# A change to a kernel

A Trainium2 kernel in Tile. Each change is traced through the code before it is run; then its result is given, and at the end why.

## The inputs

From the reference program:

~~~python
D_MODEL = 2048
BATCH = 1
SEQ = 256
DEPTH = 1
DEC_BATCH = 8
DEC_SEQ = 4
PAST_LEN = 1024
PAGE_SIZE = 128
MIX_DIM = D_MODEL
CONV_DIM = MIX_DIM // 2
ATTN_DIM = MIX_DIM - CONV_DIM
HEAD_DIM = 128
N_HEADS = ATTN_DIM // HEAD_DIM
CONV_W = 3
D_FF = 256 * ((8 * D_MODEL // 3 + 255) // 256)
PLE_DIM = 256
Q_BLOCK = 128
N_IN = 3 * CONV_DIM + 3 * ATTN_DIM + N_HEADS
EPS = 1e-6
SCALE = HEAD_DIM ** -0.5
kernel_name = "hymba_fox_shortconv_macaron_step"
_drawn_inputs = setup_inputs
def setup_inputs(seed: int = 0) -> dict:
    key = jax.random.key(seed)
    ks = jax.random.split(key, 32)
    n_pages = PAST_LEN // PAGE_SIZE
    n_used = DEC_BATCH * n_pages
    n_pool = n_used + max(1, n_used // 4)
    nrm = jax.random.normal
    f32 = jnp.float32
    page_table = jax.random.permutation(ks[0], n_pool)[:n_used].reshape(DEC_BATCH, n_pages).astype(jnp.int32)
    def gain(k, n):
        return 1.0 + 0.05 * nrm(k, (DEPTH, n), f32)
    return {
        "x_prompt": nrm(ks[1], (BATCH, SEQ, D_MODEL), f32),
        "x_sample": nrm(ks[2], (DEC_BATCH, DEC_SEQ, D_MODEL), f32),
        "p_prompt": nrm(ks[3], (DEPTH, BATCH, SEQ, PLE_DIM), f32),
        "p_sample": nrm(ks[4], (DEPTH, DEC_BATCH, DEC_SEQ, PLE_DIM), f32),
        "cache_k": nrm(ks[5], (DEPTH, n_pool, PAGE_SIZE, N_HEADS, HEAD_DIM), f32),
        "cache_v": nrm(ks[6], (DEPTH, n_pool, PAGE_SIZE, N_HEADS, HEAD_DIM), f32),
        "cache_logf": jax.nn.log_sigmoid(2.0 + nrm(ks[7], (DEPTH, n_pool, PAGE_SIZE, N_HEADS), f32)),
        "state_conv": nrm(ks[8], (DEPTH, DEC_BATCH, CONV_W - 1, CONV_DIM), f32),
        "page_table": page_table,
        "norm_ffn1": gain(ks[9], D_MODEL),
        "w_ffn1_gate": nrm(ks[10], (DEPTH, D_MODEL, D_FF), f32) * D_MODEL ** -0.5,
        "w_ffn1_up": nrm(ks[11], (DEPTH, D_MODEL, D_FF), f32) * D_MODEL ** -0.5,
        "w_ffn1_down": nrm(ks[12], (DEPTH, D_FF, D_MODEL), f32) * D_FF ** -0.5,
        "norm_mix": gain(ks[13], D_MODEL),
        "w_in": nrm(ks[14], (DEPTH, D_MODEL, N_IN), f32) * D_MODEL ** -0.5,
        "b_f": 2.0 + 0.5 * nrm(ks[15], (DEPTH, N_HEADS), f32),
        "conv_w": nrm(ks[16], (DEPTH, CONV_W, CONV_DIM), f32) * CONV_W ** -0.5,
        "norm_conv_out": gain(ks[17], CONV_DIM),
        "norm_attn_out": gain(ks[18], ATTN_DIM),
        "w_out": nrm(ks[19], (DEPTH, MIX_DIM, D_MODEL), f32) * MIX_DIM ** -0.5,
        "norm_ffn2": gain(ks[20], D_MODEL),
        "w_ffn2_gate": nrm(ks[21], (DEPTH, D_MODEL, D_FF), f32) * D_MODEL ** -0.5,
        "w_ffn2_up": nrm(ks[22], (DEPTH, D_MODEL, D_FF), f32) * D_MODEL ** -0.5,
        "w_ffn2_down": nrm(ks[23], (DEPTH, D_FF, D_MODEL), f32) * D_FF ** -0.5,
        "norm_ple": gain(ks[24], D_MODEL),
        "w_ple_gate": nrm(ks[25], (DEPTH, D_MODEL, D_MODEL), f32) * D_MODEL ** -0.5,
        "w_ple_proj": nrm(ks[26], (DEPTH, PLE_DIM, D_MODEL), f32) * PLE_DIM ** -0.5,
        "norm_final": 1.0 + 0.05 * nrm(ks[27], (D_MODEL,), f32),
    }
def setup_inputs(seed=0):
    import zlib
    import numpy as np
    out = dict(_drawn_inputs(seed))
    spreads = {}
    factors = {'norm_ffn2': 4.126, 'norm_ple': 8.0}
    for name, (base, spread) in spreads.items():
        noise = np.random.default_rng([zlib.crc32(name.encode()), seed]).standard_normal(out[name].shape)
        drawn = base * np.exp(spread * noise) if base else spread * noise
        out[name] = __import__('jax').numpy.asarray(drawn.astype(out[name].dtype))
    for name, factor in factors.items():
        out[name] = (out[name] * factor).astype(out[name].dtype)
    return out
~~~

## The kernel

This version passes the check below. Parts that the changes do not touch are left out, as marked.

~~~python
from contextlib import ExitStack
import numpy as np
import concourse.bass as bass
import concourse.tile as tile
from concourse import mybir
F32 = mybir.dt.float32
F32R = mybir.dt.float32r
I32 = mybir.dt.int32
AF = mybir.ActivationFunctionType
ALU = mybir.AluOpType
AX = mybir.AxisListType
PSUM = bass.MemoryType.PSUM
DRAM = bass.MemoryType.DRAM
P = 128
D = 2048
KT = D // P
SEQ = 256
DB = 8
DT = 4
NS = DB * DT
NT = SEQ + NS
DFF = 5632
NH = 8
CB = 8
PAGES = 8
PLE = 256
EPS = 1e-6
SCALE = P ** -0.5
NEG = -1e30
UE = 2 + SEQ + DB * 6
# ... lines 31 to 36 stand in the diff
    b, h, t = rows // 32, rows % 32 // 4, rows % 4
    parts = []
    def put(name, a):
        a = np.asarray(a, np.float32)
        full = np.zeros((P, a.shape[1]), np.float32)
        full[: a.shape[0]] = a
        at = sum(x.shape[1] for x in parts)
        CONST_COLS[name] = (a.shape[0], at, at + a.shape[1])
# ... lines 45 to 47 left out
    put("meancol", np.full((P, 1), 1.0 / D))
# ... lines 49 to 57 left out
    pb, pg = np.arange(64) // PAGES, np.arange(64) % PAGES
# ... lines 59 to 62 left out
def build(nc, tc, ctx, A, O):
    def pool(name, bufs=1, to=ctx, **k):
        return to.enter_context(tc.tile_pool(name=name, bufs=bufs, reuse_waits="tile", **k))
    v, s, g, pe, sy = nc.vector, nc.scalar, nc.gpsimd, nc.tensor, nc.sync
    cst = pool("cst")
    xp = pool("xp")
    rawp = pool("rawp", RAW)
    wsp = pool("wsp", HALVES)
    drp = pool("drp", space=DRAM)
    ps = pool("ps", 1, space=PSUM)
    def bank(tag, bufs):
# ... lines 74 to 80 stand in the diff
        n = names[spare["at"] % len(names)]
        return bank(n, dict(spare["tags"])[n])
    cols = A["consts"].shape[1]
    C = cst.tile([P, cols], F32, name="consts")
    h = cst.tile([P, KT, NT], F32, name="h")
    def const(name):
        r, a, b = CONST_COLS[name]
        return C[:r, a:b]
    ident = const("ident")
    gT = cst.tile([P, 120], F32, name="gT")
    G = {}
    def load_gains(names, at, eng):
        rows = sum(A[n].shape[0] for n in names) // P
        t = W["xs" if at == 0 else "f1"][0].tile([rows, P], F32, name=f"gn{at}", bufs=1)
        r = 0
        for name in names:
            n = A[name].shape[0] // P
            d = eng.dma_start(t[r:r + n, :], A[name].rearrange("(k p) -> k p", p=P))
            if eng is sy:
                tc.keep_in_program_order(d)
            G[name] = at + r
            r += n
        return t, at
    def turn_gains(t, at):
# ... lines 105 to 107 left out
        v.tensor_copy(gT[:, at:at + r], b[:, :r])
    def gain(name, k):
        a = G[name] + k
        return gT[:, a:a + 1]
    bf = cst.tile([NH, 1], F32, name="bf")
    wf = cst.tile([P, KT, NH], F32, name="wf")
    pidx = cst.tile([64, 1], I32, name="pidx")
    ptb = cst.tile([P, 64], I32, name="ptb")
    idx = cst.tile([P, 64], I32, name="idx")
    def small_loads():
        for to, src in ((bf, A["b_f"].rearrange("(h o) -> h o", o=1)),
                        (wf, A["w_in"][:, 6144:6152].rearrange("(k p) c -> p k c", p=P)),
                        (pidx, A["page_table"].rearrange("b (g o) -> (b g) o", o=1)),
                        (ptb, A["page_table"].rearrange("b g -> (b g)").partition_broadcast(P))):
            tc.keep_in_program_order(sy.dma_start(to, src))
        v.tensor_scalar(idx, ptb, float(P), const("iota"), ALU.mult, ALU.add)
    rs = cst.tile([P, NT], F32, name="rs")
    acc = cst.tile([P, NT], F32, name="acc")
    acc2 = cst.tile([P, NT], F32, name="acc2")
    ones = const("ones")
    diag = cst.tile([P, NT], F32, name="diag")
    n0, n1, n2 = (cst.tile([P, 3], F32, name=f"n{i}") for i in range(3))
    v.memset(n0, 1.0)
    def inv_rms(squares, width):
        m = ktbank()
        for j in range(2):
            pe.matmul(m[:, j:j + 1], squares[:, j * P:j * P + P], const("meancol"), start=True, stop=True)
        pe.matmul(m[:NS, 2:3], squares[:, SEQ:], const("meancol"), start=True, stop=True)
        v.tensor_scalar(n0[:, 0:2], m[:, 0:2], float(D // width), EPS, ALU.mult, ALU.add)
        v.tensor_scalar(n0[:NS, 2:3], m[:NS, 2:3], float(D // width), EPS, ALU.mult, ALU.add)
        s.activation(n1, n0, AF.Sqrt)
        v.reciprocal(n2, n1)
        v.scalar_tensor_tensor(n1, n2, -0.5, n0, ALU.mult, ALU.mult)
        v.tensor_tensor(n1, n1, n2, ALU.mult)
        v.scalar_tensor_tensor(n2, n1, 1.5, n2, ALU.add, ALU.mult)
        return n2
# ... lines 144 to 150 stand in the diff
        for j, n in enumerate((P, P, NS)):
            c = slice(j * P, j * P + n)
            v.tensor_scalar(diag[:n, c], ident[:n, :n], r[:n, j:j + 1], None, ALU.mult)
            pe.matmul(b[:, c], ones[:n, :P], diag[:n, c], start=True, stop=True)
        v.tensor_copy(out, b[:, :NT])
    def split(hi, lo, x, gcol):
        s.activation(hi, x, AF.Copy, scale=gcol)
        v.scalar_tensor_tensor(lo, x, gcol, hi.bitcast(F32), ALU.mult, ALU.subtract)
    X = {}
    def new_x():
        X["hi"] = xp.tile([P, KT, NT], F32R, name="xh", tag="xh")
        X["lo"] = xp.tile([P, KT, NT], F32R, name="xl", tag="xl")
    def make_x(k, gname, work):
        split(X["hi"][:, k, :], X["lo"][:, k, :], h[:, k, :], gain(gname, k))
        squares(k, work)
    def squares(k, work):
        if k == 0:
            s.activation(acc, h[:, k, :], AF.Square)
        else:
            sq = work.tile([P, NT], F32, name="sq", tag="sq", bufs=2)
            s.activation(sq, h[:, k, :], AF.Square)
            (v if k >= KT - 2 else g).tensor_tensor(acc, acc, sq, ALU.add)
    steps = []
    items = []
    state = dict(loaded=0, split=0, used=0, halves_used=0, chunk=0)
    def load_upto(n):
        while state["loaded"] < min(n, len(items)):
            it = items[state["loaded"]]
            if it["kind"] == "w":
                t = rawp.tile([P, it["nk"], 256], F32, name="wraw", tag="raw")
                d = sy.dma_start(t, it["src"].rearrange("(k p) c -> p k c", p=P))
                if state["used"] < 24:
                    tc.keep_in_program_order(d)
            else:
                t = rawp.tile([P, NH * P], F32, name="page", tag="raw")
                g.indirect_dma_start(out=t, out_offset=None, in_=it["src"],
# ... lines 187 to 190 left out
    def split_upto(n):
        while state["split"] < min(n, len(halves)):
# ... lines 193 to 198 left out
            s.activation(hi, x, AF.Copy)
            v.tensor_tensor(lo, x, hi.bitcast(F32), ALU.subtract)
            it["parts"][j] = (hi, lo)
            state["split"] += 1
    def weight(src, k0, nk, c0):
# ... lines 204 to 210 stand in the diff
        for ci, ks in enumerate(chunks):
# ... lines 212 to 218 stand in the diff
                for b in range(2):
                    o = st["ps"][b][:, :NT]
                    for j, k in enumerate(ks):
                        hi, lo = it["parts"][j // 2 * 2]
                        w = slice(b * P, b * P + P)
                        xh, xl = act(k_of(k))
                        f = ci == 0 and j == 0
                        l = last and j == len(ks) - 1
                        pe.matmul(o, hi[:, j % 2, w], xh, start=f, stop=False)
                        pe.matmul(o, hi[:, j % 2, w], xl, start=False, stop=False)
                        pe.matmul(o, lo[:, j % 2, w], xh, start=False, stop=l)
# ... lines 230 to 236 stand in the diff
            out.append(([it], fn))
        return out
    def run_steps():
        for its, _ in steps:
            items.extend(its)
            for it in its:
                if it["kind"] == "w":
                    halves.extend((it, j) for j in range(0, it["nk"], 2))
        for its, fn in steps:
# ... lines 246 to 248 left out
    def do(fn):
        steps.append(([], fn))
    deferred = []
    def defer(fn, chunks=1):
        deferred.append((state["chunk"] + chunks, fn))
    def run_deferred(force=False):
        due = [d for d in deferred if force or d[0] <= state["chunk"]]
        for d in due:
            deferred.remove(d)
        for _, fn in due:
# ... lines 259 to 265 stand in the diff
        for gi, grp in enumerate(groups):
            def start():
                H["hi"] = work().tile([P, 8, NT], F32R, name="hh", tag="hh", bufs=2)
                H["lo"] = work().tile([P, 8, NT], F32R, name="hl", tag="hl", bufs=2)
            do(start)
            for pi, pr in enumerate(grp):
                sg = {}
                def gate(b, o, sg=sg):
                    w = work()
                    t = w.tile([P, NT], F32, name="tg", tag="tg", bufs=2)
                    v.tensor_tensor(t, o, rs, ALU.mult)
                    u = w.tile([P, NT], F32, name="sg", tag="sg", bufs=2)
                    s.activation(u, t, AF.Silu)
                    r = w.tile([P, NT], F32, name="sr", tag="sr", bufs=3)
                    g.tensor_tensor(r, u, rs, ALU.mult)
                    sg[b] = r
                def up(b, o, sg=sg, pi=pi):
                    t = work().tile([P, NT], F32, name="hd", tag="hd", bufs=2)
                    v.tensor_tensor(t, o, sg[b], ALU.mult)
# ... lines 285 to 291 stand in the diff
            lastg = gi == len(groups) - 1
            for ob in range(KT // 2):
                def down(b, o, ob=ob, lastg=lastg):
                    k = 2 * ob + b
                    v.scalar_tensor_tensor(h[:, k, :], o, 0.5, h[:, k, :], ALU.mult, ALU.add)
                    if lastg:
                        if k == 0:
                            new_x()
# ... lines 300 to 306 stand in the diff
        W[name] = (pool(name, to=st, side=side), st)
    def closed(name):
        W.pop(name)[1].close()
    def x_load(c):
        xs = W["xs"][0]
        cs = slice(c * 256, c * 256 + 256)
        xa = xs.tile([P, 2, 256], F32, name="xa", tag="xa", bufs=8)
        xb = xs.tile([NS, 256], F32, name="xb", tag="xb", bufs=8)
        tc.keep_in_program_order(sy.dma_start(xa, A["x_prompt"][:, cs].rearrange("(j p) c -> p j c", p=P)))
        tc.keep_in_program_order(sy.dma_start(xb, A["x_sample"][:, cs]))
        return xa, xb
    def x_turn(k):
        xa, xb = xin[k // 2]
        w = slice(k % 2 * P, k % 2 * P + P)
# ... lines 321 to 325 left out
        split(X["hi"][:, k, :], X["lo"][:, k, :], h[:, k, :], gain("norm_ffn1", k))
    def x_squares(c):
        for k in range(4 * c, 4 * c + 4):
            squares(k, W["xs"][0])
# ... lines 330 to 336 stand in the diff
            x_turn(k)
    def first(i, c):
        run = steps[i][1]
        def fn():
            if c == 0:
                turns(0)
            if c < 3:
                defer(lambda: turns(c + 1), 1)
            if c == 3:
                x_squares(3)
                norm_scale(rs, acc, D, 1)
            run()
            if c < 3:
                x_squares(c)
        steps[i] = (steps[i][0], fn)
    for c in range(4):
        first(2 + c, c)
    def later_loads():
        t = load_gains(["norm_mix", "norm_ffn2", "norm_ple", "norm_final", "norm_conv_out", "norm_attn_out", "conv_w"], 16, sy)
        small_loads()
        defer(lambda: turn_gains(*t), 20)
    steps.insert(14, ([], lambda: closed("xs")))
    steps.insert(60, ([], later_loads))
    warm = cst.tile([P, 1], F32, name="warm")
    v.memset(warm, 1.0)
    s.activation(warm, warm, AF.Sqrt)
    a, b = CONST_COLS["ident"][1:]
    s.dma_start(C[:, a:b], A["consts"][:, a:b])
    g1 = load_gains(["norm_ffn1"], 0, s)
    for its, _ in steps[2:6]:
        items.extend(its)
# ... lines 368 to 373 left out
    tc.keep_in_program_order(sy.dma_start(C[:, b:], A["consts"][:, b:]))
    turn_gains(*g1)
    M = {}
    q, k_, za, zc = [None] * NH, [None] * NH, [None] * NH, [None] * CB
    def ttile(i, dt, name):
        return W["tq"][0].tile([P, NT], dt, name=name, tag=f"t{i}")
# ... lines 380 to 407 left out
        s.activation(e, a, AF.Exp, scale=-1.0)
# ... lines 409 to 422 left out
    def f_past():
# ... lines 424 to 485 left out
    def qk_evac(dst, base, scale, name):
        def fn(i):
            def evac(b, o):
                hh = 2 * i + b
                t = ttile(base + hh, F32, name)
                if scale is None:
                    v.tensor_tensor(t, o, rs, ALU.mult)
                else:
                    v.scalar_tensor_tensor(t, o, scale, rs, ALU.mult, ALU.mult)
                dst[hh] = t
            return evac
        return fn
    def natural(dst_prompt, dst_sample, src):
        t = ktbank()
        pe.transpose(t[:, 0:P], src[:, 0:P], ident)
        pe.transpose(t[:, P:2 * P], src[:, P:2 * P], ident)
        pe.transpose(t[:NS, 2 * P:3 * P], src[:, SEQ:], ident)
        v.tensor_copy(dst_prompt, t[:, :2 * P].rearrange("p (j c) -> p j c", c=P))
        v.tensor_copy(dst_sample, t[:NS, 2 * P:3 * P])
    def k_out(i):
        kp = W["kp"][0]
        kn = kp.tile([P, 2, 256], F32, name="kn", tag="kn", bufs=2)
        ks = kp.tile([NS, 256], F32, name="kns", tag="kns", bufs=2)
        for b in range(2):
            natural(kn[:, :, b * P:b * P + P], ks[:, b * P:b * P + P], k_[2 * i + b])
        c = slice(i * 256, i * 256 + 256)
        g.dma_start(O["k_prompt"][:, c].rearrange("(j p) c -> p j c", p=P), kn)
        g.dma_start(O["k_sample"][:, c], ks)
# ... lines 514 to 520 stand in the diff
                natural(M["vn"][:, :, c], M["vs"][:, c], t)
                if b == 1:
                    c = slice(i * 256, i * 256 + 256)
                    g.dma_start(O["v_prompt"][:, c].rearrange("(j p) c -> p j c", p=P), M["vn"][:, :, c])
                    g.dma_start(O["v_sample"][:, c], M["vs"][:, c])
            defer(out)
        return evac
    def qpad(gi):
        M.setdefault("qp", {})
        for b in range(4):
            t = W["tq"][0].tile([P, NH, 32], F32, name=f"qp{gi}{b}", tag=f"t{24 + 4 * gi + b}")
            g.memset(t, 0.0)
            M["qp"][gi, b] = t
        for hh in range(NH):
# ... lines 535 to 537 left out
    def wide(slot, name):
        return W["mix"][0].tile([P, 9 * P], F32, name=name, tag=f"wide{slot}")
    def fb_load(gi):
        t = wide("ac"[gi], f"Fb{gi}")
        g.dma_start(t[:, :PAGES * P], bass.AP(tensor=FS.tensor, offset=FS.offset + gi * 4 * NH * PAGES * P,
                                              ap=[[PAGES * P, 32], [0, 4], [1, PAGES * P]]))
        M["Fb", gi] = t
        M["s", gi] = wide("ba"[gi], f"s{gi}")[:, :PAGES * P + NS]
    def k_round(gi, r):
        its = [page(A["cache_k"], (4 * gi + b) * PAGES + r) for b in range(4)]
        def fn():
            sc = bank("sc", 1)
            kTs = {}
            def turn(hh):
                t = ktbank()
                for b in range(4):
                    pe.transpose(t[:, b * P:b * P + P], its[b]["tile"][:, hh * P:hh * P + P], ident)
                kT = W["kp"][0].tile([P, 512], F32, name="kT", tag="kT", bufs=4)
                if hh % 2:
                    v.tensor_copy(kT, t)
                else:
                    s.activation(kT, t, AF.Copy)
                kTs[hh] = kT
            def score(hh):
                for b in range(4):
                    pe.matmul(sc[32 * b:32 * b + 32, :P], M["qp"][gi, b][:, hh, :], kTs[hh][:, b * P:b * P + P],
# ... lines 564 to 568 left out
            def finish():
                for hh in range(NH - 3, NH):
                    score(hh)
                c = slice(r * P, r * P + P)
                v.scalar_tensor_tensor(M["s", gi][:, c], sc[:, :P], M["Fq"][gi], M["Fb", gi][:, c], ALU.add, ALU.subtract)
            defer(finish, 0)
        return (its, fn)
    def new_scores(gi):
        sc = ktbank()
        for hh in range(NH):
# ... lines 579 to 581 left out
        v.scalar_tensor_tensor(M["s", gi][:, PAGES * P:], sc[:, :NS], M["Fq"][gi], M["newbias"][gi], ALU.add, ALU.add)
    def softmax(gi):
        mx = W["mix"][0]
        x = M["s", gi]
        nm = mx.tile([P, 1], F32, name=f"nm{gi}")
        sm = mx.tile([P, 1], F32, name=f"sm{gi}")
        v.tensor_reduce(nm, x, AX.X, ALU.max, negate=True)
        s.activation(x, x, AF.Exp, bias=nm, accum_out=sm)
        ri = mx.tile([P, 1], F32, name=f"ri{gi}")
        v.reciprocal(ri, sm)
        M["hm", gi] = mx.tile([P, NH], F32, name=f"hm{gi}")
        v.tensor_scalar(M["hm", gi], const("headmask"), ri, None, ALU.mult)
    def probs_t(gi):
        pt = wide("cb"[gi], f"PT{gi}")
        x = M["s", gi]
        for j in range(2):
            t = ktbank()
            for i in range(4):
                c = (4 * j + i) * P
                pe.transpose(t[:, i * P:i * P + P], x[:, c:c + P], ident)
            v.tensor_copy(pt[:, j * 512:j * 512 + 512], t)
        t = ktbank()
        pe.transpose(t[:NS, :P], x[:, PAGES * P:], ident)
        v.tensor_copy(pt[:NS, 8 * P:], t[:NS, :P])
        M["PT", gi] = pt
    def v_round(gi, r):
        its = [page(A["cache_v"], (4 * gi + b) * PAGES + r) for b in range(4)]
        def fn():
            if r == 0:
                M["va", gi] = [bank("va", 2), bank("va", 2)]
            for e in range(2):
                for b in range(4):
                    pe.matmul(M["va", gi][e][32 * b:32 * b + 32, :], M["PT", gi][:, r * P + 32 * b:r * P + 32 * b + 32],
                              its[b]["tile"][:, e * 512:e * 512 + 512], start=r == 0, stop=False, tile_position=(0, 32 * b))
            if r == PAGES - 1:
                sample_out(gi)
        return (its, fn)
    def sample_out(gi):
        mx = W["mix"][0]
        for e in range(2):
            for b in range(4):
                pe.matmul(M["va", gi][e][32 * b:32 * b + 32, :], M["PT", gi][:NS, 8 * P + 32 * b:8 * P + 32 * b + 32],
                          M["vs"][:, e * 512:e * 512 + 512], start=False, stop=True, tile_position=(0, 32 * b))
        o = mx.tile([P, P], F32, name="so", tag="so", bufs=2)
        for hh in range(NH):
            src = M["va", gi][hh // 4][:, hh % 4 * P:hh % 4 * P + P]
            m = M["hm", gi][:, hh:hh + 1]
            if hh == 0:
                v.tensor_scalar(o, src, m, None, ALU.mult)
            else:
                v.scalar_tensor_tensor(o, src, m, o, ALU.mult, ALU.add)
        defer(lambda: sample_turn(gi, o))
    def sample_turn(gi, o):
        mx = W["mix"][0]
# ... lines 636 to 639 left out
        if gi == 1:
            for hh in range(NH):
                split(za[hh][0][:, SEQ:], za[hh][1][:, SEQ:], M["oS"][:, hh, :], gain("norm_attn_out", hh))
            sq = mx.tile([P, NH, NS], F32, name="sqS")
            s.activation(sq, M["oS"], AF.Square)
            v.tensor_reduce(acc[:, SEQ:], sq.rearrange("p h n -> p n h"), AX.X, ALU.add)
    def prompt_head(hh):
        w = W["vp"][0]
        bk = w.tile([P, SEQ], F32, name="bk", tag="bk", bufs=2)
        g.dma_start(bk, FP[hh, :].partition_broadcast(P))
        m = w.tile([P, 2, P], F32, name="pm", tag="pm", bufs=1)
        g.tensor_tensor(m[:, 0, :], const("tri"), bk[:, 0:P], ALU.subtract)
        g.tensor_tensor(m[:, 1, :], const("tri"), bk[:, P:], ALU.subtract)
# ... lines 653 to 658 stand in the diff
    def prompt_soft(hh, bk, m, sp, x):
        w = W["vp"][0]
        f0, f1 = M["nat"][:, 16 + hh:17 + hh], M["nat"][:, 24 + hh:25 + hh]
        v.scalar_tensor_tensor(x[:, 0:P], sp[:, 0:P], f0, m[:, 0, :], ALU.add, ALU.add)
        v.scalar_tensor_tensor(x[:, P:2 * P], sp[:, P:2 * P], f1, bk[:, 0:P], ALU.add, ALU.subtract)
        v.scalar_tensor_tensor(x[:, 2 * P:], sp[:, 2 * P:3 * P], f1, m[:, 1, :], ALU.add, ALU.add)
        st = w.tile([P, 6], F32, name="pst", tag="pst", bufs=2)
        for j, c in enumerate((slice(0, P), slice(P, 3 * P))):
            v.tensor_reduce(st[:, j:j + 1], x[:, c], AX.X, ALU.max, negate=True)
            s.activation(x[:, c], x[:, c], AF.Exp, bias=st[:, j:j + 1], accum_out=st[:, 2 + j:3 + j])
        v.reciprocal(st[:, 4:6], st[:, 2:4])
        for j, c in enumerate((slice(0, P), slice(P, 3 * P))):
            v.tensor_scalar(x[:, c], x[:, c], st[:, 4 + j:5 + j], None, ALU.mult)
    def prompt_turn(hh, x):
        w = W["vp"][0]
# ... lines 674 to 676 left out
        pT = w.tile([P, 3 * P], F32, name="pT", tag="pT", bufs=1)
        s.activation(pT, t[:, :3 * P], AF.Copy)
        defer(lambda: prompt_values(hh, pT))
    def prompt_values(hh, pT):
        w = W["vp"][0]
        o = ktbank()
# ... lines 683 to 689 stand in the diff
        else:
            sq = w.tile([P, NT], F32, name="sq", tag="sq", bufs=2)
            s.activation(sq[:, :SEQ], o[:, :SEQ], AF.Square)
            g.tensor_tensor(acc[:, :SEQ], acc[:, :SEQ], sq[:, :SEQ], ALU.add)
    def state_in():
        t = W["fp"][0].tile([16, CB * P], F32, name="stn")
        g.dma_start(t, A["state_conv"])
        b = ktbank()
        for i in range(CB):
            pe.transpose(b[:, 16 * i:16 * i + 16], t[:, i * P:i * P + P], ident[:16, :16])
        M["st"] = cst.tile([P, CB, DB, 2], F32, name="st")
        v.tensor_copy(M["st"].rearrange("p i b t -> p (i b t)"), b[:, :CB * 16])
    def conv_pair(i):
        u = {}
        def cevac(b, o):
            t = W["vp"][0].tile([P, NT], F32, name="tC", tag="tC", bufs=2)
            v.tensor_tensor(t, o, rs, ALU.mult)
            g.tensor_tensor(t, t, rs, ALU.mult)
            u["c", b] = t
        def hevac(b, o):
            w = W["vp"][0]
            i8 = 2 * i + b
            ue = w.tile([P, UE], F32, name="ue", tag="ue", bufs=2)
            us = ue[:, 2 + SEQ:].rearrange("p (b t) -> p b t", t=6)
            g.memset(ue[:, 0:2], 0.0)
            g.tensor_copy(us[:, :, 0:2], M["st"][:, i8])
# ... lines 716 to 738 left out
        def bevac(b, o):
            w = W["vp"][0]
            i8 = 2 * i + b
            t = w.tile([P, NT], F32, name="tB", tag="tB", bufs=3)
# ... lines 743 to 753 left out
            else:
                sq = w.tile([P, NT], F32, name="sq", tag="sq", bufs=2)
                s.activation(sq, t, AF.Square)
                e.tensor_tensor(acc2, acc2, sq, ALU.add)
        ks = list(range(KT))
        return (pair(A["w_in"], 1024 + i * 256, ks, xact, cevac) + pair(A["w_in"], 2048 + i * 256, ks, xact, hevac)
                + pair(A["w_in"], i * 256, ks, xact, bevac))
    def mix_start():
        opened("tq")
        opened("fp")
        fsplit()
    def kv_start():
        closed("fp")
        opened("mix")
        mx = W["mix"][0]
# ... lines 769 to 771 left out
        opened("kp")
# ... lines 773 to 775 left out
    def between(fill, marks):
        for i, f in enumerate(fill + [None]):
            for m in marks.get(i, []):
                steps.append(m if isinstance(m, tuple) else ([], m))
            if f is not None:
                steps.append(f)
    ks = list(range(KT))
    win = A["w_in"]
    do(mix_start)
# ... lines 785 to 806 stand in the diff
        at(4 * i + 4, lambda i=i: defer(lambda: k_out(i)))
    at(13, lambda: fb_load(1))
    for r in range(PAGES):
# ... lines 810 to 852 stand in the diff
    do(mix_end)
    ffn(A["w_ffn2_gate"], A["w_ffn2_up"], A["w_ffn2_down"], "norm_ple", lambda: W["f2"][0])
    E = {}
    def ple_start():
        closed("f2")
        opened("pl")
        w = W["pl"][0]
        pa = w.tile([P, 2, PLE], F32, name="pa")
        pb = w.tile([NS, PLE], F32, name="pb")
        g.dma_start(pa, A["p_prompt"].rearrange("(j p) c -> p j c", p=P))
        g.dma_start(pb, A["p_sample"])
        E["hi"] = w.tile([P, 2, NT], F32R, name="ph")
        E["lo"] = w.tile([P, 2, NT], F32R, name="plo")
        for k in range(2):
            t = ktbank()
            c = slice(k * P, k * P + P)
# ... lines 869 to 871 left out
            s.activation(E["hi"][:, k, :], t[:, :NT], AF.Copy)
            v.tensor_tensor(E["lo"][:, k, :], t[:, :NT], E["hi"][:, k, :].bitcast(F32), ALU.subtract)
        E["yn"] = w.tile([P, 2, D], F32, name="yn")
        E["ys"] = w.tile([NS, D], F32, name="ys")
    def ple_pair(i):
        sg = {}
        def gate(b, o):
            w = W["pl"][0]
            t = w.tile([P, NT], F32, name="tg", tag="tg", bufs=2)
            v.tensor_tensor(t, o, rs, ALU.mult)
            u = w.tile([P, NT], F32, name="sg", tag="sg", bufs=3)
            s.activation(u, t, AF.Sigmoid)
            sg[b] = u
        def proj(b, o):
            k = 2 * i + b
# ... lines 887 to 900 stand in the diff
        steps.extend(ple_pair(i))
    def finish():
        w = W["pl"][0]
# ... lines 904 to 915 stand in the diff
        run_steps()
_INS = {
    "x_prompt": (SEQ, D), "x_sample": (NS, D), "p_prompt": (SEQ, PLE), "p_sample": (NS, PLE),
    "cache_k": (-1, NH * P), "cache_v": (-1, NH * P), "cache_logf": (-1, P * NH), "state_conv": (DB * 2, CB * P),
    "page_table": (DB, PAGES), "norm_ffn1": (D,), "w_ffn1_gate": (D, DFF), "w_ffn1_up": (D, DFF),
    "w_ffn1_down": (DFF, D), "norm_mix": (D,), "w_in": (D, 6152), "b_f": (NH,), "conv_w": (3 * CB * P,),
    "norm_conv_out": (CB * P,), "norm_attn_out": (NH * P,), "w_out": (D, D), "norm_ffn2": (D,),
    "w_ffn2_gate": (D, DFF), "w_ffn2_up": (D, DFF), "w_ffn2_down": (DFF, D), "norm_ple": (D,),
    "w_ple_gate": (D, D), "w_ple_proj": (PLE, D), "norm_final": (D,),
}
_OUTS = [
    ("y_prompt", (SEQ, D), (1, SEQ, D)), ("y_sample", (NS, D), (DB, DT, D)),
    ("k_prompt", (SEQ, NH * P), (1, 1, SEQ, NH, P)), ("v_prompt", (SEQ, NH * P), (1, 1, SEQ, NH, P)),
    ("logf_prompt", (SEQ, NH), (1, 1, SEQ, NH)), ("conv_prompt", (2, CB * P), (1, 1, 2, CB * P)),
    ("k_sample", (NS, NH * P), (1, DB, DT, NH, P)), ("v_sample", (NS, NH * P), (1, DB, DT, NH, P)),
    ("logf_sample", (NS, NH), (1, DB, DT, NH)), ("conv_sample", (DB * 2, CB * P), (1, DB, 2, CB * P)),
]
def kernel(**inputs):
# ... lines 934 to 938 left out
    arrays, A, O = {}, {}, {}
    host = {n: np.ascontiguousarray(np.asarray(inputs[n]).reshape(shape)) for n, shape in _INS.items()}
    host["consts"] = constants()
    for name, a in host.items():
        arrays[f"in_{name}_dram"] = a
        A[name] = nc.dram_tensor(f"in_{name}_dram", a.shape, _mybir.dt.from_np(a.dtype), kind="ExternalInput").ap()
    for i, (name, shape, _) in enumerate(_OUTS):
        O[name] = nc.dram_tensor(f"out_{i}_dram", shape, F32, kind="ExternalOutput").ap()
# ... lines 947 to 950 left out
~~~

## The check

Each version is built for the chip and then run in the instruction-level simulator with its race detector on. The run must end, and the outputs must be finite and agree with the reference within bounds. A version can fail by a data race, a semaphore race, a deadlock, NaN or inf, wrong values, a read of memory that it has not written, or a refusal by the build. The simulator fills memory that was never written with NaN and refuses most reads of bytes that still belong to an earlier tile. Tile gives a tile its slot at its first write; tiles of one tag take their slots in the order in which the code first writes them, while other ready work may be reordered; a deadlock over slots is found when the kernel is built. The race detector takes semaphore waits and drains, with what follows from them, as order. Queue order serves between TensorE's matmuls and transposes, except in the row-tile case below; on another engine it does not order a compute instruction's write after an earlier compute instruction's read, whatever the distance. It also counts as data races, when nothing orders them, two engines on one PSUM bank and 32-partition quadrant, reads included; two matmuls from different row tiles of one tiling mode into one bank and quadrant; and two Pool instructions in which different Q7 cores both read or both write the same 16 partitions, the cores being counted from each operand's start partition. A wait on an engine's compute instruction covers its earlier compute instructions. Most reads of SBUF or PSUM bytes last written under another tensor's name are refused, padding included.

## Change 1, to the kernel above

~~~diff
--- before.py
+++ after.py
@@ -31,6 +31,7 @@
 RAW = 8
 HALVES = 5
 MANUAL = False
+VSTEP = 8
 CONST_COLS = {}
 def constants():
     rows = np.arange(P)
@@ -74,7 +75,7 @@
         return ps.tile([P, 512], F32, name=tag, tag=tag, bufs=bufs)
     def mmbank():
         return bank("mm", 3)
-    spare = {"tags": [("kt", 2), ("va", 2)], "at": 0}
+    spare = {"tags": [("kt", 2), ("sc", 1)], "at": 0}
     def ktbank():
         names = [n for n, c in spare["tags"] for _ in range(c)]
         spare["at"] += 1
@@ -144,7 +145,7 @@
     def norm_scale(out, squares, width, chunks):
         def sums():
             r = inv_rms(squares, width)
-            defer(lambda: spread(out, r))
+            defer(lambda: spread(out, r), 2)
         defer(sums, chunks)
     def spread(out, r):
         b = ktbank()
@@ -204,7 +205,7 @@
         return dict(kind="w", src=src[k0 * P:(k0 + nk) * P, c0:c0 + 256], nk=nk, parts={})
     def page(src, j):
         return dict(kind="p", src=src, j=j)
-    def pair(src, c0, kts, act, evac, k_of=lambda k: k, late=False):
+    def pair(src, c0, kts, act, evac, k_of=lambda k: k, late=0):
         st = {}
         out = []
         chunks = [kts[i:i + 4] for i in range(0, len(kts), 4)]
@@ -212,7 +213,7 @@
             it = weight(src, ks[0], len(ks), c0)
             def fn(ci=ci, ks=ks, it=it):
                 if ci == 0:
-                    st["ps"] = [mmbank(), mmbank()]
+                    st["ps"] = [bank("va", 2) if late else mmbank() for _ in range(2)]
                 last = ci == len(chunks) - 1
                 split_upto(state["halves_used"] + HALVES)
                 state["chunk"] += 1
@@ -230,7 +231,7 @@
                     if b == 0:
                         run_deferred()
                     if last and late:
-                        defer(lambda b=b, o=o: evac(b, o))
+                        defer(lambda b=b, o=o: evac(b, o), late)
                     elif last:
                         evac(b, o)
                 state["halves_used"] += len(ks) // 2
@@ -259,7 +260,7 @@
             fn()
     def xact(k):
         return X["hi"][:, k, :], X["lo"][:, k, :]
-    def ffn(wg, wu, wd, nextgain, work, first=False):
+    def ffn(wg, wu, wd, nextgain, work):
         npairs = DFF // 256
         groups = [range(0, 3), range(3, 6)] + [range(p, p + 4) for p in range(6, npairs, 4)]
         H = {}
@@ -285,7 +286,7 @@
                     k = 2 * pi + b
                     s.activation(H["hi"][:, k, :], t, AF.Copy)
                     v.tensor_tensor(H["lo"][:, k, :], t, H["hi"][:, k, :].bitcast(F32), ALU.subtract)
-                steps.extend(pair(wg, pr * 256, list(range(KT)), xact, gate, late=first and pr == 0))
+                steps.extend(pair(wg, pr * 256, list(range(KT)), xact, gate, late=2 if pr == 0 else 0))
                 steps.extend(pair(wu, pr * 256, list(range(KT)), xact, up))
             k0 = grp[0] * 2
             nb = 2 * len(grp)
@@ -300,7 +301,7 @@
                         make_x(k, nextgain, work())
                 steps.extend(pair(wd, ob * 256, list(range(k0, k0 + nb)),
                                   lambda k: (H["hi"][:, k, :], H["lo"][:, k, :]), down, k_of=lambda k, k0=k0: k - k0))
-        do(lambda: norm_scale(rs, acc, D, 2))
+        do(lambda: norm_scale(rs, acc, D, 3))
     W = {}
     def opened(name, side="left"):
         st = ExitStack()
@@ -330,7 +331,7 @@
     new_x()
     opened("xs", "right")
     do(lambda: opened("f1"))
-    ffn(A["w_ffn1_gate"], A["w_ffn1_up"], A["w_ffn1_down"], "norm_mix", lambda: W["f1"][0], True)
+    ffn(A["w_ffn1_gate"], A["w_ffn1_up"], A["w_ffn1_down"], "norm_mix", lambda: W["f1"][0])
     do(lambda: closed("f1"))
     def turns(c):
         for k in range(4 * c, 4 * c + 4):
@@ -514,7 +515,7 @@
     def v_evac(i):
         def evac(b, o):
             hh = 2 * i + b
-            t = W["kp"][0].tile([P, NT], F32, name="vt", tag="vt", bufs=2)
+            t = W["mix"][0].tile([P, NT], F32, name="vt", tag="vt", bufs=2)
             v.tensor_tensor(t, o, rs, ALU.mult)
             def out():
                 c = slice(hh * P, hh * P + P)
@@ -653,6 +654,7 @@
         sp = ktbank()
         pe.matmul(sp[:, 0:P], q[hh][:, 0:P], k_[hh][:, 0:P], start=True, stop=True)
         pe.matmul(sp[:, P:3 * P], q[hh][:, P:SEQ], k_[hh][:, 0:SEQ], start=True, stop=True)
+        za[hh] = (ttile(hh, F32R, f"zah{hh}"), ttile(8 + hh, F32R, f"zal{hh}"))
         x = w.tile([P, 3 * P], F32, name="px", tag="px", bufs=2)
         defer(lambda: prompt_soft(hh, bk, m, sp, x), 0)
         defer(lambda: prompt_turn(hh, x), 3)
@@ -683,7 +685,6 @@
         c = slice(hh * P, hh * P + P)
         pe.matmul(o[:, :SEQ], M["vn"][:, 0, c], pT[:, :SEQ], start=True, stop=False)
         pe.matmul(o[:, P:SEQ], M["vn"][:, 1, c], pT[:, SEQ:], start=False, stop=True)
-        za[hh] = (ttile(hh, F32R, f"zah{hh}"), ttile(8 + hh, F32R, f"zal{hh}"))
         split(za[hh][0][:, :SEQ], za[hh][1][:, :SEQ], o[:, :SEQ], gain("norm_attn_out", hh))
         if hh == 0:
             s.activation(acc[:, :SEQ], o[:, :SEQ], AF.Square)
@@ -785,22 +786,46 @@
     qe = qk_evac(q, 0, SCALE, "q")
     ke = qk_evac(k_, 8, None, "k")
     for i in range(4):
-        steps.extend(pair(win, 3072 + i * 256, ks, xact, qe(i)))
+        steps.extend(pair(win, 3072 + i * 256, ks, xact, qe(i), late=2 if i == 0 else 0))
         if i == 0:
+            do(f_past)
+        if i == 1:
             do(fgate)
-            do(f_past)
             do(state_in)
     do(lambda: run_deferred(True))
+    do(lambda: spare.update(tags=[("kt", 2), ("va", 2)]))
     do(kv_start)
     fill, marks = [], {}
     def at(i, *fns):
         marks.setdefault(i, []).extend(fns)
+    rsc = cst.tile([P, NT], F32, name="rsc")
+    def out_conv(ob):
+        def evac(b, o):
+            k = 2 * ob + b
+            t = W["vp"][0].tile([P, NT], F32, name="tB", tag="tB", bufs=3)
+            v.tensor_tensor(t, o, rsc, ALU.mult)
+            g.tensor_tensor(h[:, k, :], h[:, k, :], t, ALU.add)
+        return evac
+    def out_attn(ob):
+        def evac(b, o):
+            k = 2 * ob + b
+            w = W["vp"][0]
+            t = w.tile([P, NT], F32, name="tB", tag="tB", bufs=3)
+            v.tensor_tensor(t, o, rs, ALU.mult)
+            v.tensor_tensor(h[:, k, :], h[:, k, :], t, ALU.add)
+            if k == 0:
+                new_x()
+            make_x(k, "norm_ffn2", w)
+        return evac
     for i in range(4):
         fill += pair(win, 4096 + i * 256, ks, xact, ke(i))
-    for i in range(4):
+    for i in range(3):
         fill += pair(win, 5120 + i * 256, ks, xact, v_evac(i))
     for i in range(CB // 2):
         fill += conv_pair(i)
+    fill += pair(win, 5120 + 3 * 256, ks, xact, v_evac(3))
+    for ob in range(KT // 2):
+        fill += pair(A["w_out"], ob * 256, list(range(8)), lambda k: zc[k], out_conv(ob))
     for r in range(PAGES):
         at(1 + 3 * r // 2, k_round(0, r))
     for i in range(4):
@@ -810,43 +835,19 @@
         at(13 + 3 * r // 2, k_round(1, r))
     at(17, lambda: new_scores(0), lambda: new_scores(1), lambda: softmax(0))
     at(26, lambda: softmax(1), lambda: spare.update(tags=[("kt", 2), ("sc", 1)]), lambda: probs_t(0))
+    at(29, lambda: closed("kp"), lambda: opened("vp"))
     at(30, lambda: probs_t(1))
     for r in range(2 * PAGES):
-        at(27 + 7 * r // 2 - r // 8, v_round(r // PAGES, r % PAGES))
-    at(33, lambda: closed("kp"), lambda: opened("vp"))
+        at(27 + VSTEP * r // 2, v_round(r // PAGES, r % PAGES))
     for hh in range(NH):
-        at(35 + 5 * hh, lambda hh=hh: prompt_head(hh))
+        at(33 + 6 * hh if hh < 6 else 78 + 4 * (hh - 6), lambda hh=hh: prompt_head(hh))
+    at(76, lambda: norm_scale(rsc, acc2, CB * P, 2))
+    at(93, lambda: norm_scale(rs, acc, CB * P, 1))
     between(fill, marks)
-    rsa = cst.tile([P, NT], F32, name="rsa")
-    do(lambda: run_deferred(True))
-    do(lambda: spare.update(tags=[("kt", 2), ("va", 2)]))
-    do(lambda: norm_scale(rs, acc2, CB * P, 2))
-    def out_conv(ob):
-        def evac(b, o):
-            k = 2 * ob + b
-            t = W["vp"][0].tile([P, NT], F32, name="tB", tag="tB", bufs=3)
-            v.tensor_tensor(t, o, rs, ALU.mult)
-            g.tensor_tensor(h[:, k, :], h[:, k, :], t, ALU.add)
-        return evac
-    def out_attn(ob):
-        def evac(b, o):
-            k = 2 * ob + b
-            w = W["vp"][0]
-            t = w.tile([P, NT], F32, name="tB", tag="tB", bufs=3)
-            v.tensor_tensor(t, o, rsa, ALU.mult)
-            v.tensor_tensor(h[:, k, :], h[:, k, :], t, ALU.add)
-            if k == 0:
-                new_x()
-            make_x(k, "norm_ffn2", w)
-        return evac
-    for ob in range(KT // 2):
-        steps.extend(pair(A["w_out"], ob * 256, list(range(8)), lambda k: zc[k], out_conv(ob), late=ob == 0))
-        if ob == 0:
-            do(lambda: norm_scale(rsa, acc, CB * P, 3))
     for ob in range(KT // 2):
         steps.extend(pair(A["w_out"], ob * 256, list(range(8, 16)), lambda k: za[k - 8], out_attn(ob)))
     def mix_end():
-        norm_scale(rs, acc, D, 2)
+        norm_scale(rs, acc, D, 3)
         for n in ("vp", "mix", "tq"):
             closed(n)
         opened("f2")
@@ -887,14 +888,17 @@
             w = W["pl"][0]
             v.tensor_tensor(sg[b], o, sg[b], ALU.mult)
             v.tensor_tensor(h[:, k, :], h[:, k, :], sg[b], ALU.add)
-            y = w.tile([P, NT], F32, name="yt", tag="yt", bufs=3)
-            s.activation(y, h[:, k, :], AF.Copy, scale=gain("norm_final", k))
+            y = w.tile([P, NT], F32, name="yt", tag="yt", bufs=4)
+            if k < KT - 2:
+                s.activation(y, h[:, k, :], AF.Copy, scale=gain("norm_final", k))
+            else:
+                v.tensor_scalar(y, h[:, k, :], gain("norm_final", k), None, ALU.mult)
             squares(k, w)
             if k == KT - 1:
                 s.activation(warm, warm, AF.Sqrt)
             c = slice(k * P, k * P + P)
-            defer(lambda: natural(E["yn"][:, :, c], E["ys"][:, c], y))
-        return (pair(A["w_ple_gate"], i * 256, ks, xact, gate)
+            defer(lambda: natural(E["yn"][:, :, c], E["ys"][:, c], y), 2)
+        return (pair(A["w_ple_gate"], i * 256, ks, xact, gate, late=1 if i == 0 else 0)
                 + pair(A["w_ple_proj"], i * 256, [0, 1], lambda k: (E["hi"][:, k, :], E["lo"][:, k, :]), proj))
     do(ple_start)
     for i in range(KT // 2):
@@ -904,12 +908,17 @@
         run_deferred(True)
         r = inv_rms(acc, D)
         yp = O["y_prompt"].rearrange("(j p) c -> p j c", p=P)
-        for c in (slice(0, D // 2), slice(D // 2, D)):
+        for i in range(4):
+            c = slice(i * 512, i * 512 + 512)
             v.tensor_scalar(E["yn"][:, 0, c], E["yn"][:, 0, c], r[:, 0:1], None, ALU.mult)
-            s.activation(E["yn"][:, 1, c], E["yn"][:, 1, c], AF.Copy, scale=r[:, 1:2])
+            if i % 2:
+                s.activation(E["yn"][:, 1, c], E["yn"][:, 1, c], AF.Copy, scale=r[:, 1:2])
+            else:
+                v.tensor_scalar(E["yn"][:, 1, c], E["yn"][:, 1, c], r[:, 1:2], None, ALU.mult)
+                c2 = slice(i * 512, i * 512 + 1024)
+                s.activation(E["ys"][:, c2], E["ys"][:, c2], AF.Copy, scale=r[:NS, 2:3])
             sy.dma_start(yp[:, :, c], E["yn"][:, :, c])
-        g.tensor_scalar(E["ys"], E["ys"], r[:NS, 2:3], None, ALU.mult)
-        sy.dma_start(O["y_sample"], E["ys"])
+        s.dma_start(O["y_sample"], E["ys"])
         closed("pl")
     do(finish)
     with (tc.manual_schedule(engines={mybir.EngineType.PE}) if MANUAL else ExitStack()):
~~~

### Trace

1. The hunks, in order.
 - `VSTEP = 8` is a new constant for the spacing of the `v_round` marks.
 - `spare` starts as `("kt", 2), ("sc", 1)` instead of kt/va.
 - `norm_scale` defers `spread` by 2 chunks.
 - `pair` takes `late` as a number. A late pair draws its two accumulators from tag `va` and defers its evacuation by that number.
 - `ffn` loses `first`; its `pr == 0` gate pair has late=2, and its closing norm waits 3 chunks.
 - The `vt` tile moves from pool `kp` to pool `mix`.
 - The `za[hh]` tiles are made in `prompt_head`, not in `prompt_values`.
 - The q pair 0 is late, `f_past`/`fgate` move, and `spare` becomes kt/va before `kv_start`.
 - The fourth V pair moves behind the conv pairs. The conv half of `w_out` joins `fill`, with `rsc` replacing `rs` in it.
 - The marks are renumbered: kp/vp at 29, v rounds on step 4, heads, two norms. Two forced `run_deferred` calls go away there.
 - `ple_pair` uses 4 `yt` buffers, a VectorE form for the last two k, natural deferred by 2, and late=1 at i=0.
 - `finish` scales and stores in four pieces, and stores `ys` from ScalarE.

2. Positions in `fill`. A pair over `ks` of 16 gives four chunks.
 - K pairs: 4 * 4 = 16, indices 0..15.
 - V pairs 0..2: 12, indices 16..27.
 - Conv: 4 pairs * 3 * 4 = 48, indices 28..75.
 - V pair 3: indices 76..79.
 - `out_conv`: 8 pairs of two chunks = 16, indices 80..95.

 A mark at i runs before fill i.

3. Do the late pairs collide on `va`? In ffn1 and the q phase `spare` holds kt and sc, so `ktbank` does not draw va. The forced `run_deferred(True)` precedes the switch to kt/va. At 26 `spare` returns to kt/sc, and `M["va", gi]` is taken at 27 and later. The last K round is at 13 + 21 // 2 = 23 and its `finish` has delay 0, so the use of `sc` by `ktbank` from 26 follows it. The PSUM total is 3 mm + 2 kt + 2 va + 1 sc = 8 banks, as the geometry allows. This closes.

4. Does late=2 on an ffn gate pair find `sg[b]` in time? The gate pair has four chunks and the up pair four more. The gate evacuation runs two chunks after the gate's last one, so two chunks before `up` reads `sg[b]`. For ffn1, `norm_scale(rs, acc, D, 1)` at c = 3 puts sums at the same fourth chunk or nearby, and spread two chunks later; it was queued before the gate, and `for _, fn in due` keeps list order. With ffn2, a delay of 3 puts sums at chunk 3 and spread at chunk 5, while the gate is deferred from chunk 4 to chunk 6. This closes.

5. Is the shared `n2`/`diag` safe with two norms in the mixer? The norm at 76 runs sums in fill 77 and spread in fill 79. The first `out_conv` evacuation is in fill 81, after `rsc` is written. The norm at 93 runs sums in fill 93 and spread in fill 95, and the first `out_attn` comes after 95. The last reader of the old `rs` is `v_evac(3)` in fill 79. The windows do not overlap.

6. Does closing `kp` at 29 cut off a user? `k_out(3)` is marked at 16 and deferred once; kT ends at 23; `vt` now lives in `mix`. The first `cevac` is in fill 31, after `opened("vp")`. This closes.

7. `za[hh]` earlier: heads are at 33, 39, 45, 51, 57, 63, 78, 82. The q and k reads by the two matmuls stand before the `ttile` calls, and k transposes and `new_scores` ended by 17. `sample_turn(1)` writes `za[hh][0][:, SEQ:]` after mark 87, when all eight tiles exist. This closes.

8. V by head: head 6 at 78 has `prompt_turn` in fill 80 and `prompt_values` in fill 81. `v_evac(3)` runs in fill 79 and its `out` in fill 80, so `M["vn"]` columns 768..1023 precede the read. Heads 0..5 use columns below 768, written by fill 28. The prompt side closes.

9. V on the sample side: who writes `M["vs"]` before `sample_out`? The writer is `natural(M["vn"][:, :, c], M["vs"][:, c], t)` with `c = slice(hh * P, hh * P + P)`. Pairs 0..2 give hh 0..5, columns 0..767. Pair 3 gives hh 6 and 7, columns 768..1023, in fill 80.

 The rounds are at `27 + VSTEP * r // 2` = 27 + 4r: r=0 at 27, r=4 at 43, r=7 at 55, r=8 at 59, r=15 at 87. At r == 7, `v_round(0, 7)` calls `sample_out(0)` directly, not deferred. It runs for e = 1 a matmul whose moving operand is `M["vs"][:, 512:1024]`.

 So at mark 55 columns 768..1023 are read, and their first printed writer comes 25 fills later. Before the change the fourth V pair ended at fill 31, ahead of the same call.

10. Could something else cover those bytes? Dependencies follow the order in which the code issues accesses, so a later write becomes a write after the read, not its source. `M["vs"]` is made in `kv_start`, in left-out lines; whether they initialise it cannot be seen, though the printed `natural` calls would fill it fully. `mix` opens after `f1`, `xs` and `fp` have closed, so the bytes may have belonged to earlier tiles, or may never have been written. Either way the read has no valid data under this name. For gi = 1, `sample_out(1)` at 87 is after fill 80 and is sound.

11. The rest of the diff. In `finish`, c2 is 0..1023 at i = 0 and 1024..2047 at i = 2, covering `ys`; the last `ys` DMA follows both. ScalarE scaling by a `[P, 1]` operand is legal, as the Trainium skill's ScalarE page states for scale operands. The `ple` proj pair has one chunk, so gate late=1 runs in that chunk's `run_deferred` at b = 0, before `proj` reads `sg`, for both b. This closes.

12. Weighing: banks, norms, heads and the output stage hold. The fourth V pair at fills 76..79 against `sample_out(0)` at mark 55 fails on every schedule, since the code issues the read first. The forecast is a refused read of unwritten or foreign bytes in `M["vs"]`. NaN carried onward is the nearest alternative.

Verdict before the run: it reads memory that it has not written, or goes out of bounds (chance of passing: 4 in 100).

### Result

The version read memory that it had not written, or went out of bounds.

~~~text
RuntimeError: Attempt to read data for sbuf tensor vs_10942 (id: 1722) accessed memory that's potentially conflicting with
  - wl_10179 (line 390, 
~~~

## Trying a fix

Step 9 found this. The tensor `vs_10942` is `M["vs"]`, and the line on `wl_10179` is cut, with likely an earlier holder of the bytes. A repair must postpone group 0's new-token product for `e` = 1 past fill 80, yet free both `va` banks for group 1.

~~~diff
--- before.py
+++ after.py
@@ -614,5 +614,6 @@
                 for b in range(4):
                     pe.matmul(M["va", gi][e][32 * b:32 * b + 32, :], M["PT", gi][:, r * P + 32 * b:r * P + 32 * b + 32],
-                              its[b]["tile"][:, e * 512:e * 512 + 512], start=r == 0, stop=False, tile_position=(0, 32 * b))
+                              its[b]["tile"][:, e * 512:e * 512 + 512], start=r == 0,
+                              stop=gi == 0 and e == 1 and r == PAGES - 1, tile_position=(0, 32 * b))
             if r == PAGES - 1:
                 sample_out(gi)
@@ -620,5 +621,5 @@
     def sample_out(gi):
         mx = W["mix"][0]
-        for e in range(2):
+        for e in range(1 + gi):
             for b in range(4):
                 pe.matmul(M["va", gi][e][32 * b:32 * b + 32, :], M["PT", gi][:NS, 8 * P + 32 * b:8 * P + 32 * b + 32],
@@ -632,5 +633,18 @@
             else:
                 v.scalar_tensor_tensor(o, src, m, o, ALU.mult, ALU.add)
-        defer(lambda: sample_turn(gi, o))
+        if gi == 0:
+            M["so"] = o
+        else:
+            defer(lambda: sample_turn(gi, o))
+    def sample_rest():
+        o = M["so"]
+        t = ktbank()
+        for b in range(4):
+            pe.matmul(t[32 * b:32 * b + 32, :], M["PT", 0][:NS, 8 * P + 32 * b:8 * P + 32 * b + 32],
+                      M["vs"][:, 512:1024], start=True, stop=True, tile_position=(0, 32 * b))
+        for hh in range(4, NH):
+            c = slice(hh % 4 * P, hh % 4 * P + P)
+            v.scalar_tensor_tensor(o, t[:, c], M["hm", 0][:, hh:hh + 1], o, ALU.mult, ALU.add)
+        defer(lambda: sample_turn(0, o))
     def sample_turn(gi, o):
         mx = W["mix"][0]
@@ -843,4 +857,5 @@
         at(33 + 6 * hh if hh < 6 else 78 + 4 * (hh - 6), lambda hh=hh: prompt_head(hh))
     at(76, lambda: norm_scale(rsc, acc2, CB * P, 2))
+    at(81, sample_rest)
     at(93, lambda: norm_scale(rs, acc, CB * P, 1))
     between(fill, marks)
~~~

At mark 55 only columns 0..511 of `vs` are read. The other half is read at mark 81, after fill 80, and is added to `o` with the same head mask. The printed tags leave `PT0` and both `so` buffers in place until then, and group 1 turns its result later. The extra `ktbank` tile is used at once. The remaining risk is a hidden use in left-out lines or a second fault of the large change after fill 55. Chance of passing: 80 in 100.

The patched version passed the check.

The run confirms that reading `vs` columns 512..1023 for group 0 at mark 81 passes; the patched version was not run on a chip. The patch cures the fault. It gives up group 0's early finish: `o` is held, and `sample_turn(0, o)` comes after mark 81. "A repair must postpone" is too strong: moving `v_evac(3)` back ahead of the conv pairs would also put the writer before mark 55.

## Why change 1 failed

The deciding rule, that most reads of bytes that still belong to an earlier tile are refused, comes from the check. Before the change the fourth V pair stood at fills 28..31, so its deferred `natural` wrote the last columns of `vs` in fill 32, and round 7 of group 0 stood at mark 51. A chip would be harmed: by the code, group 0's heads 6 and 7 would multiply probabilities by leftover bytes.

The trace in hindsight. The forecast before the run was right, and step 9 decided it.

Step 1 is false in "Two forced `run_deferred` calls go away there": the hunk removes one `do(lambda: run_deferred(True))`; the one before `kv_start` stays.

Step 10 rested on left-out lines for any initialisation of `M["vs"]` and for whose bytes `mix` inherited. The message settles for this run that the bytes read potentially conflict with the earlier tile `wl`, and so settles step 12's doubt in favour of a refused read over NaN. The patched version passed, so no further fault that the check would find was hidden behind this one.

To carry over. When a producer is moved later in an interleaved schedule, compute the step of its last deferred write and compare it with every consumer, including direct calls such as `sample_out` at the end of a round that read the whole width.
